# A change to a kernel

A Trainium2 kernel in Tile. Each change is traced through the code before it is run; then its result is given, and at the end why.

## The inputs

From the reference program:

~~~python
D_MODEL = 1024
BATCH = 1
SEQ = 2048
DEPTH = 1
MIX_WIDTH = D_MODEL
RWKV_WIDTH = MIX_WIDTH // 2
RWKV_HEAD_DIM = 64
RWKV_HEADS = RWKV_WIDTH // RWKV_HEAD_DIM
RWKV_DECAY_LORA = 64
RWKV_AAA_LORA = 64
RWKV_GATE_LORA = 128
RWKV_GN_EPS = 64e-5
GLA_WIDTH = MIX_WIDTH - RWKV_WIDTH
GLA_HEADS = 4
GLA_DV = GLA_WIDTH // GLA_HEADS
GLA_DK = GLA_DV // 2
GLA_KEY_WIDTH = GLA_HEADS * GLA_DK
GLA_GATE_LORA = 16
GLA_GATE_TEMP = 16.0
GLA_CHUNK = 64
CONV_WIDTH = 3
PLE_DIM = 256
D_FF = -(-8 * D_MODEL // (3 * 256)) * 256
NORM_EPS = 1e-6
RWKV_SPLITS = (RWKV_WIDTH, 2 * RWKV_WIDTH, 3 * RWKV_WIDTH,
               3 * RWKV_WIDTH + 2 * RWKV_DECAY_LORA,
               3 * RWKV_WIDTH + 2 * RWKV_DECAY_LORA + RWKV_AAA_LORA)
RWKV_IN_WIDTH = RWKV_SPLITS[-1] + RWKV_GATE_LORA
GLA_SPLITS = (2 * GLA_KEY_WIDTH + GLA_WIDTH, 2 * GLA_KEY_WIDTH + 2 * GLA_WIDTH)
GLA_IN_WIDTH = GLA_SPLITS[-1] + 2 * GLA_GATE_LORA
IN_WIDTH = RWKV_IN_WIDTH + GLA_IN_WIDTH
~~~

## The kernel

This version passes the check below. Parts that the changes do not touch are left out, as marked.

~~~python
from contextlib import ExitStack
import concourse.bass as bass
import concourse.tile as tile
from concourse import mybir
from concourse.masks import make_identity
F32 = mybir.dt.float32
F32R = mybir.dt.float32r
U8 = mybir.dt.uint8
BF16 = mybir.dt.bfloat16
AF = mybir.ActivationFunctionType
ALU = mybir.AluOpType
PSUM = bass.MemoryType.PSUM
DRAM = bass.MemoryType.DRAM
T = 2048
D = 1024
KT = 8
NQ = 4
TQ = 512
XW = TQ + 2
NB = (0, 256), (256, 258)
NFT = 27
DFF = 2816
NFF = DFF // 128
KAPPA = 0.6065306597126334
EPS = 1e-6
GN_EPS = 64e-5
FT_W, FT_AL, FT_G = 0, 1, 2
def ft_rkv(i, p):
    return 3 + 4 * i + p
FT_Q, FT_K, FT_V, FT_GG = 15, 17, 19, 23
PV_MU = 0
PV_W0 = 15
PV_A0 = 23
PV_KK = 27
PV_KA = 31
PV_RK = 35
PV_LNW = 39
PV_LNB = 43
PV_CONV = 47
PV_AB = 71
PV_GN = 75
PV_NF = 76
NPV = 84
ORDER = "h h p0 h p1 h p2 h h p3".split(), "p0 p1 h h p2 p3 h h".split()
POOLS = "c E yp sp bgp utp x psf psq psc".split()
GRAM_1 = (-1, 0, 2, 4)
CUT = {0: 12, 7: 8}
LAG, NW, NAD, AHEAD = 2, 2, 3, 2
class K:
    pass
def mm3(nc, out, ah, al, bh, bl, start, stop, **kw):
    nc.tensor.matmul(out, ah, bh, start=start, stop=False, **kw)
    nc.tensor.matmul(out, ah, bl, start=False, stop=False, **kw)
    nc.tensor.matmul(out, al, bh, start=False, stop=stop, **kw)
def setup(ctx, tc, k):
    nc = tc.nc
    c = ctx.enter_context(tc.tile_pool(name="const", bufs=1, reuse_waits="tile"))
    k.const = c
    k.ident = c.tile([128, 128], F32, name="ident")
    make_identity(nc, k.ident)
    k.pv = c.tile([128, NPV], F32, name="pv")
    nc.sync.dma_start(k.pv, k.a["pv"])
    k.dT = c.tile([128, 4, 2, 32], F32, name="dT")
def col(k, i, n=1):
    return k.pv[:, i:i + n]
def phase_a(ctx, ctr, ctb, tc, k):
    nc = tc.nc
    V, S, G = nc.vector, nc.scalar, nc.gpsimd
    opener = lambda ctx, **kw0: lambda name, bufs=1, **kw: ctx.enter_context(tc.tile_pool(name=name, bufs=bufs, reuse_waits="tile", **kw0, **kw))
# ... lines 70 to 86 left out
    mu1 = c.tile([128, 15], F32, name="mu1")
    V.tensor_scalar(mu1, col(k, PV_MU, 15), -1.0, 1.0, op0=ALU.mult, op1=ALU.add)
    muh = c.tile([128, 15], F32, name="muh")
    V.tensor_scalar(muh, col(k, PV_MU, 15), 0.5, None, op0=ALU.mult)
    w0h = c.tile([128, 8], F32, name="w0h")
    V.tensor_scalar(w0h, col(k, PV_W0, 8), 0.5, None, op0=ALU.mult)
    a0h = c.tile([128, 4], F32, name="a0h")
    V.tensor_scalar(a0h, col(k, PV_A0, 4), -0.5, None, op0=ALU.mult)
    kks = c.tile([128, 4], F32, name="kks")
    V.tensor_scalar(kks, col(k, PV_KK, 4), 0.7071067811865476, None, op0=ALU.mult)
    ka1 = c.tile([128, 4], F32, name="ka1")
    V.tensor_scalar(ka1, col(k, PV_KA, 4), -0.5, 1.0, op0=ALU.mult, op1=ALU.add)
    kah = c.tile([128, 4], F32, name="kah")
    V.tensor_scalar(kah, col(k, PV_KA, 4), -0.5, None, op0=ALU.mult)
    bo = cr.tile([128, 128], F32, name="bo")
# ... lines 102 to 104 left out
    m64 = cr.tile([128, TQ], BF16, name="m64")
    V.memset(m64, 1.0)
    V.memset(m64.rearrange("p (c t) -> p c t", t=64)[:, :, 0:1], 0.0)
    m128 = c.tile([128, TQ], BF16, name="m128")
# ... lines 109 to 112 left out
    sg16 = c.tile([128, 1], F32, name="sg16")
    V.memset(sg16[0:64], 0.0625)
    V.memset(sg16[64:128], -0.0625)
    nmix = c.tile([128, D], F32, name="nmix")
    nc.sync.dma_start(nmix, a["norm_mix_pre"].to_broadcast([128, D]))
    V.tensor_scalar(nmix, nmix, D ** 0.5, None, op0=ALU.mult)
    def stacked(parts, dst, low):
        raw = pp.tile([128, TQ], F32, tag="u", bufs=2, name="raw")
        for r, src in parts:
            nc.sync.dma_start(raw[r], src)
        rows = slice(0, parts[-1][0].stop)
        S.copy(dst[rows], raw[rows])
        for o, r in low:
            V.tensor_sub(o[r], raw[r], dst[r].bitcast(F32))
    R = lambda u, v: slice(32 * u, 32 * v)
    wup = [cr.tile([128, 512], F32R, name=f"wup{d}") for d in range(2)]
    wupl = cr.tile([128, 512], F32R, name="wupl")
    for d in range(2):
        src = a["w_up"][64 * d:64 * d + 64]
        stacked([(R(0, 2), src), (R(2, 4), src)], wup[d], [(wupl, R(2 * d, 2 * d + 2))])
    aup = cr.tile([128, 512], F32R, name="aup")
    aupl = cr.tile([64, 512], F32R, name="aupl")
    stacked([(R(0, 2), a["a_up"][0:64]), (R(2, 4), a["a_up"][0:64])], aup, [(aupl, R(0, 2))])
    aug = c.tile([96, 512], F32R, name="aug")
    stacked([(R(u, u + 1), a["a_up"][64:96]) for u in range(3)], aug, [(aug, R(2, 3))])
    gup = cr.tile([128, 512], F32, name="gup")
    nc.sync.dma_start(gup, a["g_up"])
    msk = c.tile([128, 6, 128], U8, name="msk")
    mk0 = c.tile([128, 128], BF16, name="mk0")
    mf = pp.tile([128, TQ], F32, tag="u", bufs=2, name="mf")[:, :128]
    mg = pp.tile([128, TQ], F32, tag="u", bufs=2, name="mg")[:, :128]
    LV = [64, 32, 16, 8, 4, 2, 1]
    prev = None
    for li, n in enumerate([128] + LV):
# ... lines 147 to 150 left out
        G.affine_select(v, v, pattern=[[-n, nb], [0, n]], compare_op=ALU.is_ge, fill=0.0, base=0, channel_multiplier=1)
        G.affine_select(v, v, pattern=[[n, nb], [0, n]], compare_op=ALU.is_gt, fill=0.0, base=n, channel_multiplier=-1)
        if li > 0:
            d = pp.tile([128, TQ], F32, tag="s", bufs=2, name="mdiff")[:, :128]
# ... lines 155 to 160 left out
    kz = [c.tile([128, TQ], F32, name=f"kz{li}") for li in range(7)]
    for li in range(7):
        G.memset(kz[li], 0.0)
    SF = c.tile([64, 4, 128], F32, name="SF")
    V.memset(SF, 0.0)
    def weights(ft, first):
        wh = wp.tile([128, KT, 128], F32R, tag="wh", name="wh")
        wl = wp.tile([128, KT, 128], F32R, tag="wl", name="wl")
# ... lines 169 to 173 left out
        for j in range(0, KT, n):
            wr = wp.tile([128, n, 128], F32, tag="wr", bufs=3, name="wr")
# ... lines 176 to 182 left out
    hal = [c.tile([128, KT, 6], F32R, name=f"hal{t}") for t in "hl"]
    def normed(src, n):
        xt = xtp.tile([128, D], F32, tag="xt", bufs=3, name="xt")
        for r, t in src:
            nc.sync.dma_start(xt[r], a["x"][t])
        st = xtp.tile([128, 2], F32, tag="st", bufs=4, name="st")
        for c in range(2):
            jk = ps.tile([128, 512], F32, tag="psz", name="jk")
            S.activation(jk[:n], xt[:n, 512 * c:512 * c + 512], AF.Square, accum_out=st[:n, c:c + 1])
        V.scalar_tensor_tensor(st[:n, 0:1], st[:n, 0:1], D * EPS, st[:n, 1:2], op0=ALU.add, op1=ALU.add)
        G.tensor_tensor(st[:n, 1:2], st[:n, 0:1], k.mhalf[:n], op=ALU.pow)
        V.scalar_tensor_tensor(xt[:n], xt[:n], st[:n, 1:2], nmix[:n], op0=ALU.mult, op1=ALU.mult)
        return xt
    def halo():
        xt = normed([(slice(2 * i, 2 * i + 2), slice(TQ * (i + 1) - 1, TQ * (i + 1) + 1)) for i in range(NQ - 1)], 6)
        pt = ps.tile([128, 512], F32, tag="psz", name="pt")
        for j in range(KT):
            nc.tensor.transpose(pt[:, 6 * j:6 * j + 6], xt[:6, j * 128:j * 128 + 128], k.ident[:6, :6])
        pv = pt[:, :6 * KT].rearrange("p (j t) -> p j t", t=6)
        S.copy(hal[0], pv)
        V.tensor_sub(hal[1], pv, hal[0].bitcast(F32))
    def make_xn(q):
# ... lines 205 to 208 left out
        x = [[xp.tile([128, KT, n], F32R, tag=f"x{t}{c}", bufs=1, name=f"x{t}{c}") for t in "hl"] for c, (_, n) in enumerate(NB)]
        for i in range(4):
            xt = ready[i] if i < 3 else tile_(i)
            for g in range(2):
                js = slice(4 * g, 4 * g + 4)
                pt = ps.tile([128, 512], F32, tag="psz", name="pt")
# ... lines 215 to 233 left out
    def zmat(ft, x, zp=zp):
        wh, wl = weights(ft, k.q == 0)
        z = zp.tile([128, XW], F32, tag="z", name="z")
        for (c0, n), (xh, xl) in zip(NB, x):
            pz = ps.tile([128, 512], F32, tag="psz", name="pz")
            for j in range(KT):
                mm3(nc, pz[:, :n], wh[:, j], wl[:, j], xh[:, j], xl[:, j], j == 0, j == KT - 1)
            S.copy(z[:, c0:c0 + n], pz[:, :n])
        return z
    def mixed(z, i, out):
        s = pp.tile([128, TQ], F32, tag="s", bufs=2, name="s")
        G.tensor_add(s, z[:, 0:TQ], z[:, 2:TQ + 2])
        V.tensor_scalar(out, z[:, 1:TQ + 1], mu1[:, i:i + 1], None, op0=ALU.mult)
        V.scalar_tensor_tensor(out, s, muh[:, i:i + 1], out, op0=ALU.mult, op1=ALU.add)
        return out
    def tokmajor(f, dst, pool, tag):
        pt = pool.tile([128, 512], F32, tag=tag, name="pt")
        for j in range(4):
            nc.tensor.transpose(pt[:, 128 * j:128 * j + 128], f[:, 128 * j:128 * j + 128], k.ident)
        S.copy(dst, pt)
    def lora(q, x):
        zt = lambda name: zp.tile([128, XW], F32, tag="z", name=name)[:, :TQ]
# ... lines 256 to 263 left out
        for d in range(2):
            o, w = R(2 * d, 2 * d + 2), R(2 - 2 * d, 4 - 2 * d)
            td = lp.tile([128, TQ], F32R, tag=f"tw{d}", name=f"tw{d}")
# ... lines 267 to 270 left out
        raw = zt("al")
# ... lines 272 to 276 left out
        ta = lp.tile([128, TQ], F32R, tag="al", name="ta")
# ... lines 278 to 280 left out
        tg = alp.tile([96, TQ], F32R, tag="al", name="tg")
# ... lines 282 to 284 left out
        sg = lp.tile([128, TQ], F32, tag="sg", name="sg")
        mixed(zmat(FT_G, x), 2, sg)
        S.activation(sg, sg, AF.Tanh, scale=0.5)
        V.tensor_scalar(sg, sg, 0.5, 0.5, op0=ALU.mult, op1=ALU.add)
        return ts, ta, sg, tg
    def rwkv_pair(q, p, x, lo):
# ... lines 291 to 293 left out
        t = lambda tag, bufs=1: pp.tile([128, TQ], F32, tag=tag, bufs=bufs, name=tag)
# ... lines 295 to 299 left out
        pg = ps2.tile([128, 512], F32, tag="ps2", name="pg")
# ... lines 301 to 311 left out
        pa = ps2.tile([128, 512], F32, tag="ps2", name="pa")
# ... lines 313 to 315 left out
        S.activation(ta, pa, AF.Tanh, bias=a0h[:, p:p + 1], scale=-0.5)
        sq = t("sq")
        S.activation(sq, kr, AF.Square, scale=col(k, PV_KK + p))
        pss = ps2.tile([128, 512], F32, tag="ps2", name="pss")
# ... lines 320 to 322 left out
        S.activation(sq, sq, AF.Exp, scale=-0.5)
# ... lines 324 to 334 left out
        V.scalar_tensor_tensor(rk[h0], r[h0], rks[h0], P1[h0], op0=ALU.mult, op1=ALU.mult)
        V.scalar_tensor_tensor(rk[h1], r[h1], rks[h1], P0[h1], op0=ALU.mult, op1=ALU.mult)
        pb = ps2.tile([128, 512], F32, tag="ps2", name="pb")
# ... lines 338 to 342 left out
        for d in range(2):
            pu = ps2.tile([128, 512], F32, tag="ps2", name="pu")
# ... lines 345 to 352 left out
            E = pp.tile([128, 8, 65], F32, tag="E", bufs=1, name="E")
# ... lines 354 to 358 left out
            st = pp.tile([128, 8, 2, 64], F32, tag="st", bufs=2, name="st")
# ... lines 360 to 362 left out
            st = pp.tile([128, 8, 2, 64], F32, tag="st", bufs=2, name="st")
# ... lines 364 to 366 left out
    def conv(z, i, out, eng):
        t = gp.tile([128, TQ], F32, tag="cv", bufs=1, name="cv")
        w = lambda j: col(k, PV_CONV + 8 * j + i)
        S.activation(t, z[:, 1:TQ + 1], AF.Identity, scale=w(1))
        V.scalar_tensor_tensor(t, z[:, 0:TQ], w(0), t, op0=ALU.mult, op1=ALU.add)
        V.scalar_tensor_tensor(t, z[:, 2:TQ + 2], w(2), t, op0=ALU.mult, op1=ALU.add)
        s = gp.tile([128, TQ], F32, tag="cs", bufs=1, name="cs")
        S.activation(s, t, AF.Tanh, scale=0.5)
        V.scalar_tensor_tensor(out, s, 1.0, t, op0=ALU.add, op1=ALU.mult)
    def gla(q, x, al):
        ts_ = slice(q * TQ, q * TQ + TQ)
        t = lambda tag, bufs=1, n=TQ: gp.tile([128, n], F32, tag=tag, bufs=bufs, name=tag)
        for i in range(2):
            ab = abp.tile([128, 2, TQ], F32, tag="ab", name="ab")
            bx = gp.tile([128, 2, TQ], F32, tag="bx", name="bx")
            for hh in range(2):
                h = 2 * i + hh
                pg = ps3.tile([128, 512], F32, tag="ps3", name="pgl")
# ... lines 385 to 419 left out
    def gla_head(q, h, b, q2, k2, vt):
        t = lambda tag, bufs=1: gp.tile([128, TQ], F32, tag=tag, bufs=bufs, name=tag)
        F_, B_ = slice(0, 64), slice(64, 128)
# ... lines 423 to 425 left out
        S.activation(qh, b, AF.Exp, scale=sg16)
# ... lines 427 to 431 left out
        S.activation(kh, kh, AF.Exp, scale=0.0625)
# ... lines 433 to 438 left out
        for li in (6, 0, 1, 2, 3, 4, 5):
            pl = ps3.tile([128, 512], F32, tag="ps3", name="pl")
# ... lines 441 to 471 left out
        po = ps3.tile([128, 512], F32, tag="ps3", name="po")
        pi = ps3.tile([128, 512], F32, tag="ps3", name="pi")
# ... lines 474 to 485 left out
        S.activation(ot, po, AF.Copy, scale=1.0 / 64.0)
# ... lines 487 to 493 left out
        lo = lora(q, x)
# ... lines 495 to 511 left out
def embeddings(k, p, ps):
    nc = k.nc
    wh = p.tile([128, 2, D], F32R, name="wph")
    wl = p.tile([128, 2, D], F32R, name="wpl")
    for j in range(2):
        raw = p.tile([128, D], F32, tag="et", bufs=2, name="wpr")
# ... lines 518 to 520 left out
    for i in range(T // 128):
        ts = slice(128 * i, 128 * i + 128)
        pr = p.tile([128, 256], F32, tag="pr", bufs=2, name="pr")
        nc.sync.dma_start(pr, k.a["p"][ts])
        pt = ps.tile([128, 512], F32, tag="pe", name="pte")
# ... lines 526 to 528 left out
        eh = p.tile([128, 2, 128], F32R, tag="eh", name="eh")
        el = p.tile([128, 2, 128], F32R, tag="el", name="el")
        nc.scalar.copy(eh, pv)
        nc.vector.tensor_sub(el, pv, eh.bitcast(F32))
        et = p.tile([128, D], F32, tag="et", bufs=2, name="et")
        for c in range(2):
            cs = slice(512 * c, 512 * c + 512)
            pe = ps.tile([128, 512], F32, tag="pe", name="pe_")
# ... lines 537 to 540 left out
def phase_b(ctx, ctr, tc, k):
    nc = tc.nc
    V, S, G = nc.vector, nc.scalar, nc.gpsimd
    opener = lambda ctx, **kw0: lambda name, bufs=1, **kw: ctx.enter_context(tc.tile_pool(name=name, bufs=bufs, reuse_waits="tile", **kw0, **kw))
# ... lines 545 to 548 left out
    k.sbt = np_.tile([128, 4, 128], F32, name="sbt")
    psg = poolr("psg", 2, space=PSUM)
    mask = k.mask
    HR = [slice(0, 64), slice(64, 128)]
# ... lines 553 to 555 left out
    FG = ((0, 1), (1, 0))
    def quad(u, d, q):
        return 4 * u.m + q if d == 0 else 7 - 4 * u.m - q
    def grams(u):
        u.lst = np_.tile([128, 32, 32], F32, tag="lst", name="lst")
        u.X = {}
        p = u.p
        for q in range(4):
            for d in range(2):
                c0 = 4 * quad(u, d, q)
                x = u.X[d, q] = xps[u.i % 2].tile([128, 4, 6, 64], F32, tag="x", name="x")
                ar = ip.tile([128, 4, 2, 64], F32, tag="ar", name="ar")
                nc.sync.dma_start(ar, k.d["ar"][p, d, :, c0:c0 + 4])
                bk = ip.tile([128, 4, 2, 64], F32, tag="bk", name="bk")
                nc.sync.dma_start(bk, k.d["bk"][p, d, :, c0:c0 + 4])
                pg = [psg.tile([128, 4, 2, 64], F32, tag="psg", name="pg") for _ in range(2)]
# ... lines 572 to 577 left out
                pt = psg.tile([128, 4, 2, 64], F32, tag="psg", name="pt")
# ... lines 579 to 586 left out
    def inverse(u):
        L = np_.tile([128, 32, 32], F32, tag="L", name="L")
        V.transpose(L, u.lst.rearrange("p c t -> p t c"))
        U = u.U = np_.tile([128, 32, 32], F32, tag="U", name="U")
        V.tensor_copy(U, L)
        tmp = np_.tile([128, 256], F32, tag="tmp", name="tmp")
        cut = CUT.get(u.i, 0)
        tmv = np_.tile([128, 256], F32, tag="tmv", name="tmv") if cut else None
# ... lines 595 to 604 left out
    def inverse2(u):
        ut = utp.tile([128, 32, 32], F32, tag="ut", name="ut")
        V.transpose(ut.rearrange("p c t -> p t c"), u.U)
        un = np_.tile([128, 32, 32], F32, tag="L", name="un")
        V.transpose(un.rearrange("p c s -> p s c"), u.U.rearrange("p t s -> p s t"))
        qs = np_.tile([128, 32, 32], F32, tag="U", name="qs")
        u.inv = (ut, un), qs
        for d in range(2):
            f, g = FG[d]
            pq = psq.tile([128, 16, 32], F32, tag="psq", name="pq")
# ... lines 615 to 619 left out
    def inverse3(u, half):
        ub = ubd[half]
        uts, qs = u.inv
        pq = psq.tile([128, 16, 32], F32, tag="psq", name="pq2")
# ... lines 624 to 636 left out
    def fetch_r(u, e):
        nonlocal ai
        d, c0 = e % 2, 4 * quad(u, e % 2, e // 2)
        u.ad[d, e // 2] = ad = adt[ai % len(adt)]
        ai += 1
        for h in range(2):
            nc.sync.dma_start(ad[HR[h], h, :, 1 - h, :], k.d["ar"][u.p, d, HR[h], c0:c0 + 4, 1, :])
    def fetch_a(u, e):
        d, c0 = e % 2, 4 * quad(u, e % 2, e // 2)
        for h in range(2):
            nc.sync.dma_start(u.X[d, e // 2][HR[h], :, cA[h], :], k.d["ar"][u.p, d, HR[h], c0:c0 + 4, 0, :])
    def values(u, d, q):
        c = quad(u, d, q)
        sv = SV[u.p, d, c] = sp.tile([128, 2, 4, 64], F32, tag=f"sv{d}", bufs=2, name="sv")
        nc.sync.dma_start(sv[64:128, 0], k.d["v"][2 * u.p, :, 4 * c:4 * c + 4])
        nc.sync.dma_start(sv[0:64, 1], k.d["v"][2 * u.p + 1, :, 4 * c:4 * c + 4])
        if u.m == 0 and q == 0:
            for h in range(2):
                V.memset(sv[HR[h], h, 3 * d], 0.0)
    def prod(u, s):
        nonlocal wi
        d, t = s % 2, s // 2
        q = t // 2
        j0 = 2 * (t % 2 ^ d)
        x = u.X[d, q]
        ub = ubd[q // 2]
        pt = ps.tile([128, 4, 128], F32, tag="ps", name="pt1")
        for j in range(2):
            nc.tensor.transpose(pt[:, j], x[:, j0 + j, 2:4, :], k.ident)
        t1 = sp.tile([128, 2, 128], F32, tag="t1", bufs=2, name="t1")
        S.copy(t1, pt[:, 0:2])
        for j in range(2):
            nc.tensor.matmul(pt[:, 2 + j], ub[:, 8 * d + 4 * (q % 2) + j0 + j], t1[:, j], start=True, stop=True)
        w = wpi[wi % NW]
        wi += 1
        for h in range(2):
            S.copy(w[HR[h], h], pt[HR[h], 2:4])
        ph = ps.tile([128, 2, 2, 128], F32, tag="ps", name="ph")
        for h in range(2):
            for j in range(2):
                nc.tensor.matmul(ph[:, h, j], w[:, h, j], x[:, j0 + j, 4 * h:4 * h + 2, :], start=True, stop=True)
        u.H[s] = Ht = sp.tile([128, 2, 2, 128], F32, tag="H", bufs=4, name="Ht")
        V.tensor_tensor(Ht, ph, u.ad[d, q][:, :, j0:j0 + 2].rearrange("p h c b t -> p h c (b t)"), op=ALU.add)
    def fin(u, s):
# ... lines 681 to 683 left out
        if t % 2 == 0:
            u.pf[d] = psf.tile([128, 2, 4, 64], F32, tag=f"pf{d}", name="pf")
# ... lines 686 to 697 left out
        if t % 2 == 1:
            gi = c // 2
            if (p, gi) not in Y:
                Y[p, gi] = yp.tile([128, 8, 64], F32, tag="y", bufs=6, name="y")
# ... lines 702 to 711 left out
    def groupnorm(p, gi, y):
        cs = slice(8 * gi, 8 * gi + 8)
        st = yp.tile([128, 8, 3], F32, tag="gst", bufs=2, name="gst")
# ... lines 715 to 717 left out
        sq = psq.tile([128, 8, 64], F32, tag="psq", name="sq")
# ... lines 719 to 722 left out
        rs = st[:, :, 2:3].to_broadcast([128, 8, 64])
# ... lines 724 to 728 left out
        yn = yp.tile([128, 8, 2, 64], F32, tag="yn", bufs=1, name="yn")
# ... lines 730 to 733 left out
        for h in range(2):
            bv = bgp.tile([128, 512], F32, tag="bvl", name="bvl")
            gg = bgp.tile([128, 512], F32, tag="ggl", name="ggl")
# ... lines 737 to 742 left out
    def features(pp, yn, bg, c0):
        v4 = lambda ap: ap.rearrange("p (j t) -> p j t", t=64)
        for b in range(2):
            pt = psq.tile([128, 4, 2, 64], F32, tag="psq", name="pty")
# ... lines 747 to 762 left out
    SV, Y = {}, {}
    def gram(i):
        next(units[i].gr)
# ... lines 766 to 777 left out
        elif n in sz:
# ... lines 779 to 782 left out
    def cleared(shape, name):
        t = c.tile(shape, F32, name=name)
        v = t.rearrange("p a b -> p (a b)") if len(shape) == 3 else t.rearrange("p a b c d -> p (a b c d)") if len(shape) == 5 else t.rearrange("p a b c -> p (a b c)")
        S.activation(v.rearrange("p (n t) -> p n t", t=128), k.ident.unsqueeze(1).to_broadcast([128, v.shape[-1] // 128, 128]), AF.Copy, scale=0.0)
        return t
    i64 = c.tile([128, 64], F32, name="i64")
# ... lines 789 to 816 left out
    steps = [(u, s) for u in units for s in range(16)]
    def ahead(f, u, e):
        if u.i + e // 8 < len(units):
            f(units[u.i + e // 8], e % 8)
# ... lines 821 to 858 left out
def gla_tail(k, yp, ip, ps):
    nc = k.nc
    V, S, G = nc.vector, nc.scalar, nc.gpsimd
    B_ = slice(64, 128)
    state = [None] * 4
    def step(q, h):
        qi = yp.tile([128, 2, 512], F32, tag="yn", name="qi")
        nc.sync.dma_start(qi[B_, 0], k.d["qb"][h, :, q * TQ:q * TQ + TQ])
        nc.sync.dma_start(qi[B_, 1].rearrange("p (j f) -> p j f", j=4), k.d["ib"][h, :, 4 * q:4 * q + 4])
        o = ip.tile([128, 4, 128], F32, tag="bvl", name="ol")
        nc.sync.dma_start(o, k.d["o"][q * TQ:q * TQ + TQ, 128 * h:128 * h + 128].rearrange("(j p) f -> p j f", p=128))
        sg = ip.tile([128, 512], F32, tag="ggl", name="sgl")
        nc.sync.dma_start(sg, k.d["sg"][128 * h:128 * h + 128, q * TQ:q * TQ + TQ])
        po = ps.tile([128, 4, 128], F32, tag="psg", name="po")
# ... lines 873 to 882 left out
        st = yp.tile([128, 8], F32, tag="stt", bufs=2, name="stt")
# ... lines 884 to 888 left out
        def late():
            pt = ps.tile([128, 4, 128], F32, tag="psg", name="pto")
            for j in range(4):
                nc.tensor.transpose(pt[:, j], o[:, j], k.ident)
            V.scalar_tensor_tensor(sg, pt.rearrange("p j t -> p (j t)"), k.gnh, sg, op0=ALU.mult, op1=ALU.mult)
            nc.sync.dma_start(k.d["y"][4 + h, :, q * TQ:q * TQ + TQ], sg)
        return late
    lag = []
    def run(q, h):
        if q is not None:
            lag.append(step(q, h))
        if len(lag) > (q is not None):
            lag.pop(0)()
    seq = [(q, h) for q in range(NQ - 1, -1, -1) for h in range(4)] + [(None, None)]
    return [(lambda a: lambda: run(*a))(a) for a in seq]
OPS = ("B11", "T2", "B21", "T3", "T1", "T4", "B22")
PAIRS = ((11, 10), (9, 8), (7, 6), (5, 4), (15, 14), (13, 12), (3, 2), (1, 0))
def split_into(nc, hi, lo, src, eng):
    nc.scalar.copy(hi, src)
    eng.tensor_sub(lo, src, hi.bitcast(F32))
def slots(pool, names):
    return {o: [[pool.tile([128, 2, 512], F32R, tag=f"{o}{j}{t}", bufs=1, name=f"{o}{t}") for t in "hl"] for j in range(2)] for o in names}
def row_quads(src, r0, n, j):
    return [src[r0 + j], src[r0 + n + j]]
def out_weights(ctx, tc, k):
    nc = tc.nc
    V, G = nc.vector, nc.gpsimd
    w = k.mvr = ctx.enter_context(tc.tile_pool(name="mvr", bufs=1, side="right", reuse_waits="tile"))
    with ExitStack() as c2:
        rp = c2.enter_context(tc.tile_pool(name="mvw", bufs=1, side="right", reuse_waits="tile"))
        mv = slots(w, OPS[:4])
        for j in range(4):
            raw = rp.tile([128, 2, 2, 512], F32, tag="raw", name="raww")
            for h, s in enumerate(row_quads(k.a["w_out"], 0, 4, j)):
                nc.sync.dma_start(raw[:, h].rearrange("p n f -> p (n f)"), s)
            to = lambda o: [t[:, j % 2] for t in mv[o][j // 2]]
            split_into(nc, *to("B11"), raw[:, 0, 0], G)
            split_into(nc, *to("B21"), raw[:, 1, 0], G)
            V.tensor_sub(raw[:, 0, 1], raw[:, 1, 1], raw[:, 0, 1])
            split_into(nc, *to("T3"), raw[:, 0, 1], G)
            V.tensor_add(raw[:, 1, 1], raw[:, 0, 1], raw[:, 0, 0])
            split_into(nc, *to("T2"), raw[:, 1, 1], G)
    return mv
def broadcast(k, pool, n, **kw):
    t = pool.tile([128, D], F32, name=n, **kw)
    k.nc.sync.dma_start(t, k.a[n].to_broadcast([128, D]))
    return t
def phase_c(ctx, tc, k, mv):
    nc = tc.nc
    V, S, G = nc.vector, nc.scalar, nc.gpsimd
    a = k.a
    pool = lambda name, bufs, **kw: ctx.enter_context(tc.tile_pool(name=name, bufs=bufs, reuse_waits="tile", **kw))
# ... lines 941 to 945 left out
    cp = pool("cc", 9)
    rs = pool("rs", 4)
    bp = pool("bc", 1)
    psB = pool("psB", 2, space=PSUM)
    psC = pool("psC", 2, space=PSUM)
    pst = pool("pst", 2, space=PSUM)
    psA = k.psA
    mv = dict(mv)
    mv.update(slots(sl, OPS[4:]))
    def rest_of_first():
        for j in range(4):
            raw = rp.tile([128, 2, 2, 512], F32, tag="raw", name="raww")
            for h, s in enumerate(row_quads(a["w_out"], 0, 4, j)):
                nc.sync.dma_start(raw[:, h].rearrange("p n f -> p (n f)"), s)
            to = lambda o: [t[:, j % 2] for t in mv[o][j // 2]]
            V.tensor_sub(raw[:, 0, 1], raw[:, 0, 1], raw[:, 0, 0])
            split_into(nc, *to("T1"), raw[:, 0, 1], V)
            V.tensor_sub(raw[:, 1, 0], raw[:, 1, 0], raw[:, 1, 1])
            V.tensor_add(raw[:, 1, 0], raw[:, 1, 0], raw[:, 0, 1])
            split_into(nc, *to("T4"), raw[:, 1, 0], G)
            split_into(nc, *to("B22"), raw[:, 1, 1], G)
    def sums(e, src, r0, n, j):
        raw = rp.tile([128, 2, 2, 512], F32, tag="raw", name="rawt")
        for h, s in enumerate(row_quads(src, r0, n, j)):
            nc.sync.dma_start(raw[:, h].rearrange("p n f -> p (n f)"), s)
        t3 = tp.tile([128, 512], F32, tag="s1", name="t3")
        G.tensor_sub(t3, raw[:, 1, 1], raw[:, 0, 1])
        G.tensor_sub(raw[:, 0, 1], raw[:, 0, 1], raw[:, 0, 0])
        G.tensor_add(raw[:, 0, 0], t3, raw[:, 0, 0])
        G.tensor_sub(raw[:, 1, 0], raw[:, 1, 0], raw[:, 0, 0])
        for i, t in enumerate((raw[:, 0, 1], raw[:, 0, 0], t3, raw[:, 1, 0])):
            nc.sync.dma_start(k.d["mt"][e, i, :, j], t)
    def moving(e, src, r0, n):
        new = {}
        for i, o in enumerate(OPS):
            pool = w if o in OPS[:4] else sl
            new[o] = []
            for b in range(0, n, 2):
                m = min(2, n - b)
                raw = cp.tile([128, 2, 512], F32, tag="t", name="rawm")[:, :m]
                if o[0] == "B":
                    r, c = r0 + n * (o[1] == "2") + b, 512 * (o[2] == "2")
                    nc.sync.dma_start(raw, src[r:r + m, :, c:c + 512].rearrange("j p f -> p j f"))
                else:
                    nc.sync.dma_start(raw, k.d["mt"][e, int(o[1]) - 1, :, b:b + m])
                hl = [pool.tile([128, 2, 512], F32R, tag=f"{o}{b // 2}{t}", bufs=1, name=f"{o}{t}")[:, :m] for t in "hl"]
                split_into(nc, *hl, raw, (V, G)[b // 2])
                new[o].append(hl)
        mv.clear()
        mv.update(new)
    w = k.mvr
    def load(parts, n):
        raw = rp.tile([128, 2, 2, 4, 128], F32, tag="raw", name="raws")
        for m, p in enumerate(parts):
            if n == 4:
                nc.sync.dma_start(raw[:, m].rearrange("p k j f -> p (k j) f"), p)
            else:
                for h in range(2):
                    nc.sync.dma_start(raw[:, m, h, :n], p[:, n * h:n * h + n])
        return raw
    def stationary(raw, n):
        A = lambda m, h: raw[:, m, h, :n]
        t = lambda tag: tp.tile([128, 4, 128], F32, tag=tag, name=tag)[:, :n]
        out = {}
        def put(o, src, eng):
            hl = out[o] = [sp.tile([128, 4, 128], F32R, tag="s" + x, name="s" + x)[:, :n] for x in "hl"]
            split_into(nc, *hl, src, eng)
        s1 = t("s1")
        V.tensor_add(s1, A(1, 0), A(1, 1))
        put(1, A(0, 0), G)
        V.tensor_sub(A(1, 0), A(0, 0), A(1, 0))
        V.tensor_sub(A(0, 0), s1, A(0, 0))
        put(6, A(0, 0), G)
        put(2, A(0, 1), G)
        put(7, A(1, 0), G)
        put(5, s1, V)
        put(4, A(1, 1), V)
        V.tensor_sub(A(0, 1), A(0, 1), A(0, 0))
        put(3, A(0, 1), G)
        return out
    late = []
    def products(st, n, t):
        def prod(bank, p, o, first):
            sh, s_l = st[p]
            for j in range(n):
                mm3(nc, bank, sh[:, j], s_l[:, j], mv[o][j // 2][0][:, j % 2], mv[o][j // 2][1][:, j % 2], first and j == 0, j == n - 1, skip_group_check=not first)
        A = psA.tile([128, 512], F32, tag="pA", name="pA")
        B = psB.tile([128, 512], F32, tag="pB", name="pB")
        C = psC.tile([128, 512], F32, tag="pC", name="pC")
        u = lambda tag: up.tile([128, 512], F32, tag=tag, name=tag)
        prod(A, 1, "B11", True)
        p1 = u("p1")
        S.copy(p1, A)
        prod(B, 6, "T2", True)
        u2 = u("u2")
        V.tensor_add(u2, B, p1)
        prod(A, 2, "B21", False)
        prod(B, 7, "T3", False)
        u3 = u("u3")
        V.tensor_add(u3, B, p1)
        while late and late[0][0] <= t:
            late.pop(0)[1]()
        prod(C, 5, "T1", True)
        c = [cp.tile([128, D], F32, tag="t", name="c") for _ in range(2)]
        V.tensor_add(c[1][:, 512:], C, u3)
        prod(B, 4, "T4", False)
        V.tensor_add(c[1][:, :512], B, p1)
        prod(C, 3, "B22", False)
        V.tensor_add(c[0][:, 512:], C, u2)
        return A, c
    def root(parts):
        st = rs.tile([128, 4], F32, tag="st", name="st")
        for i in range(2):
            jk = pst.tile([128, 512], F32, tag="pt", name="jk")
            S.activation(jk, parts[i], AF.Square, accum_out=st[:, i:i + 1])
        V.tensor_add(st[:, 2:3], st[:, 0:1], st[:, 1:2])
        V.tensor_scalar(st[:, 2:3], st[:, 2:3], 1.0 / D, EPS, op0=ALU.mult, op1=ALU.add)
        G.tensor_tensor(st[:, 3:4], st[:, 2:3], k.mhalf, op=ALU.pow)
        return st[:, 3:4]
    halves = lambda t: [t[:, :512], t[:, 512:]]
    def residual(c, r, x, out):
        V.scalar_tensor_tensor(out, c, r, x, op0=ALU.mult, op1=ALU.add)
    def transposed(x, dst, scale):
        xv = x.rearrange("p (k t) -> p k t", t=128)
        for g in range(2):
            pt = pst.tile([128, 4, 128], F32, tag="pt", name="pt")
            for j in range(4):
                nc.tensor.transpose(pt[:, j], xv[:, 4 * g + j], k.ident)
            if scale:
                V.tensor_tensor(xv[:, 4 * g:4 * g + 4], pt, col(k, PV_NF + 4 * g, 4).unsqueeze(2).to_broadcast([128, 4, 128]), op=ALU.mult)
            else:
                S.copy(xv[:, 4 * g:4 * g + 4], pt)
        nc.sync.dma_start(dst, xv)
    def xtile(src):
        x = cp.tile([128, D], F32, tag="t", name="x")
        nc.sync.dma_start(x, src)
        return x
    rows = lambda name, i: (k.d[name] if name in k.d else a[name])[128 * i:128 * i + 128]
    def post_out(t, c_, A, c):
        x = [None, None]
        for m in (1, 0):
            i = PAIRS[c_][m]
            x[m] = xtile(rows("x", i))
            r = root([A, c[0][:, 512:]] if m == 0 else halves(c[1]))
            if m == 0:
                V.tensor_mul(c[0][:, :512], A, k.norm[:, :512])
                G.tensor_mul(c[0][:, 512:], c[0][:, 512:], k.norm[:, 512:])
            else:
                G.tensor_mul(c[1], c[1], k.norm)
            residual(c[m], r, x[m], c[m])
            nc.sync.dma_start(rows("h", i), c[m])
            r = root(halves(c[m]))
            S.activation(x[m], c[m], AF.Copy, scale=r)
        def turn():
            for m in (1, 0):
                q = 512 * m + 128 * (c_ % 4)
                transposed(x[m], k.d["hT"][c_ // 4, :, :, q:q + 128].rearrange("k p t -> p k t"), True)
        late.append((t + 2, turn))
    gate = []
    def post_gate(A, c):
        S.activation(c[1], c[1], AF.Silu)
        S.activation(c[0][:, :512], A, AF.Silu)
        S.activation(c[0][:, 512:], c[0][:, 512:], AF.Silu)
        gate[:] = c
    def post_up(blk, fp, A, c):
        V.tensor_mul(c[0][:, :512], A, gate[0][:, :512])
        V.tensor_mul(c[0][:, 512:], c[0][:, 512:], gate[0][:, 512:])
        G.tensor_mul(c[1], c[1], gate[1])
        for m in range(2):
            for n in range(2):
                nc.sync.dma_start(k.d["hid"][4 * blk:4 * blk + 4, :, n, 2 * fp + m].rearrange("c p t -> p c t"), c[m][:, 512 * n:512 * n + 512].rearrange("p (c t) -> p c t", t=128))
    def post_down(t, g, c_, A, c):
        x = [xtile(k.d["f"][c_, m]) for m in range(2)] if g else None
        if g == 0:
            S.copy(c[0][:, :512], A)
        else:
            G.tensor_add(c[1], c[1], x[1])
            V.tensor_add(c[0][:, :512], A, x[0][:, :512])
            V.tensor_add(c[0][:, 512:], c[0][:, 512:], x[0][:, 512:])
        if g < 2:
            for m in (1, 0):
                nc.sync.dma_start(k.d["f"][c_, m], c[m])
            return
        for m in (1, 0):
            i = PAIRS[c_][m]
            nc.sync.dma_start(x[m], rows("h", i))
            r = root(halves(c[m]))
            G.tensor_mul(c[m], c[m], k.norm)
            residual(c[m], r, x[m], x[m])
            nc.sync.dma_start(rows("h2", i), x[m])
        def turn():
            for m in (1, 0):
                transposed(x[m], k.d["h2T"][c_, :, m], False)
        late.append((t + 2, turn))
    def post_ple(c_, A, c):
        for m in (1, 0):
            i = PAIRS[c_][m]
            x = xtile(rows("e", i))
            if m == 0:
                V.tensor_add(c[0][:, :512], A, k.pgb[:, :512])
                V.tensor_add(c[0][:, 512:], c[0][:, 512:], k.pgb[:, 512:])
            else:
                G.tensor_add(c[1], c[1], k.pgb)
            S.activation(c[m], c[m], AF.Sigmoid)
            V.tensor_mul(c[m], c[m], x)
            nc.sync.dma_start(x, rows("h2", i))
            r = root(halves(c[m]))
            G.tensor_mul(c[m], c[m], k.norm)
            residual(c[m], r, x, c[m])
            nc.sync.dma_start(k.out[128 * i:128 * i + 128], c[m])
    class Epoch:
        pass
    def epoch(src, r0, n, parts, post):
        e = Epoch()
        e.src, e.r0, e.n, e.parts, e.post = src, r0, n, parts, post
        return e
    tok = lambda c_, m: slice(128 * PAIRS[c_][m], 128 * PAIRS[c_][m] + 128)
    E = [epoch(a["w_out"], 0, 4, [lambda c_=c_: [k.d["y"][:, :, tok(c_, m)].rearrange("k p t -> p k t") for m in range(2)] for c_ in range(8)],
# ... lines 1164 to 1167 left out
    for g in range(3):
        n = 4 if g < 2 else 3
        E.append(epoch(a["ffn_down"], 8 * g, n, [lambda c_=c_, g=g, n=n: [k.d["hid"][c_, :, m, 8 * g:8 * g + 2 * n] for m in range(2)] for c_ in range(8)],
                       [(lambda t, A, c, c_=c_, g=g: post_down(t, g, c_, A, c)) for c_ in range(8)]))
    E.append(epoch(a["ple_gate"], 0, 4, [lambda c_=c_: [k.d["h2T"][c_, :, m] for m in range(2)] for c_ in range(8)],
                   [(lambda t, A, c, c_=c_: post_ple(c_, A, c)) for c_ in range(8)]))
    NORM = {0: "norm_mix_post", 3: "norm_ffn_post", 6: "norm_ple"}
    steps = [(e, i) for e in range(len(E)) for i in range(len(E[e].parts))]
    SUMS = {0: (5, 6, 6, 7)}
    def prepare(t):
        if t >= len(steps):
            return None
        e, i = steps[t]
        return stationary(load(E[e].parts[i](), E[e].n), E[e].n)
    st = prepare(0)
    rest_of_first()
    for t, (e, i) in enumerate(steps):
        ep = E[e]
        if i == 0 and e in NORM:
            k.norm = broadcast(k, bp, NORM[e], tag="norm")
            if e == len(E) - 1:
                k.pgb = broadcast(k, cp, "ple_gate_b", tag="t")
        nx = prepare(t + 1)
        A, c = products(st, ep.n, t)
# ... lines 1192 to 1200 left out
        st = nx
def consts(tc, k):
    nc = k.nc = tc.nc
    k.mhalf = k.const.tile([128, 1], F32, name="mhalf")
    nc.vector.memset(k.mhalf, -0.5)
    k.one = k.const.tile([128, 1], F32, name="one")
    nc.vector.memset(k.one, 1.0)
    k.gnh = k.const.tile([128, 1], F32, name="gnh")
    nc.vector.tensor_scalar(k.gnh, col(k, PV_GN), 0.5, None, op0=ALU.mult)
    k.dec = k.const.tile([128, 4, 16], F32, name="dec")
    k.mask = []
    for d in range(2):
        m = k.const.tile([128, 2, 64], BF16, name=f"gm{d}")
# ... lines 1214 to 1220 left out
DR = {
# ... lines 1222 to 1225 left out
def host_layout(I):
    import numpy as np
    f = lambda n: np.asarray(I[n])[0]
    A = {}
# ... lines 1230 to 1237 left out
    cp = lambda v: list(v.reshape(-1, 128))
# ... lines 1239 to 1259 left out
        A[n] = np.ascontiguousarray(f(n).reshape(8, 128, NFF, 128).transpose(2, 1, 0, 3))
# ... lines 1261 to 1265 left out
        A[n] = f(n).reshape(1, D)
    return A
def body(tc, k):
    with ExitStack() as ctx:
        setup(ctx, tc, k)
        consts(tc, k)
        dp = ctx.enter_context(tc.tile_pool(name="dram", bufs=1, reuse_waits="tile", space=DRAM))
        k.d = {n: dp.tile(list(s), F32, name="d_" + n) for n, s in DR.items()}
        k.ws = dp.tile([2, NFT, 128, KT, 128], F32, name="d_ws")
# ... lines 1275 to 1288 left out
        k.psA = ctx.enter_context(tc.tile_pool(name="psA", bufs=2, side="right", reuse_waits="tile", space=PSUM))
        mv = out_weights(ctx, tc, k)
# ... lines 1291 to 1293 left out
def kernel(**inputs):
# ... lines 1295 to 1297 left out
    A = host_layout(inputs)
    nc = _bacc.Bacc("TRN2", target_bir_lowering=False, num_devices=1)
    k = K()
    k.a = {n: nc.dram_tensor("in_" + n, v.shape, mybir.dt.from_np(v.dtype), kind="ExternalInput").ap() for n, v in A.items()}
    k.out = nc.dram_tensor("out_0", (T, D), F32, kind="ExternalOutput").ap()
# ... lines 1303 to 1307 left out
~~~

## The check

Each version is built for the chip and then run in the instruction-level simulator with its race detector on. The run must end, and the outputs must be finite and agree with the reference within bounds. A version can fail by a data race, a semaphore race, a deadlock, NaN or inf, wrong values, a read of memory that it has not written, or a refusal by the build. The simulator fills memory that was never written with NaN and refuses most reads of bytes that still belong to an earlier tile. Tile gives a tile its slot at its first write; tiles of one tag take their slots in the order in which the code first writes them, while other ready work may be reordered; a deadlock over slots is found when the kernel is built.

## Change 1, to the kernel above

~~~diff
--- before.py
+++ after.py
@@ -903,9 +903,9 @@
     return [(lambda a: lambda: run(*a))(a) for a in seq]
 OPS = ("B11", "T2", "B21", "T3", "T1", "T4", "B22")
 PAIRS = ((11, 10), (9, 8), (7, 6), (5, 4), (15, 14), (13, 12), (3, 2), (1, 0))
-def split_into(nc, hi, lo, src, eng):
+def split_into(nc, hi, lo, src):
     nc.scalar.copy(hi, src)
-    eng.tensor_sub(lo, src, hi.bitcast(F32))
+    nc.vector.tensor_sub(lo, src, hi.bitcast(F32))
 def slots(pool, names):
     return {o: [[pool.tile([128, 2, 512], F32R, tag=f"{o}{j}{t}", bufs=1, name=f"{o}{t}") for t in "hl"] for j in range(2)] for o in names}
 def row_quads(src, r0, n, j):
@@ -922,12 +922,12 @@
             for h, s in enumerate(row_quads(k.a["w_out"], 0, 4, j)):
                 nc.sync.dma_start(raw[:, h].rearrange("p n f -> p (n f)"), s)
             to = lambda o: [t[:, j % 2] for t in mv[o][j // 2]]
-            split_into(nc, *to("B11"), raw[:, 0, 0], G)
-            split_into(nc, *to("B21"), raw[:, 1, 0], G)
+            split_into(nc, *to("B11"), raw[:, 0, 0])
+            split_into(nc, *to("B21"), raw[:, 1, 0])
             V.tensor_sub(raw[:, 0, 1], raw[:, 1, 1], raw[:, 0, 1])
-            split_into(nc, *to("T3"), raw[:, 0, 1], G)
+            split_into(nc, *to("T3"), raw[:, 0, 1])
             V.tensor_add(raw[:, 1, 1], raw[:, 0, 1], raw[:, 0, 0])
-            split_into(nc, *to("T2"), raw[:, 1, 1], G)
+            split_into(nc, *to("T2"), raw[:, 1, 1])
     return mv
 def broadcast(k, pool, n, **kw):
     t = pool.tile([128, D], F32, name=n, **kw)
@@ -959,20 +959,20 @@
                 nc.sync.dma_start(raw[:, h].rearrange("p n f -> p (n f)"), s)
             to = lambda o: [t[:, j % 2] for t in mv[o][j // 2]]
             V.tensor_sub(raw[:, 0, 1], raw[:, 0, 1], raw[:, 0, 0])
-            split_into(nc, *to("T1"), raw[:, 0, 1], V)
+            split_into(nc, *to("T1"), raw[:, 0, 1])
             V.tensor_sub(raw[:, 1, 0], raw[:, 1, 0], raw[:, 1, 1])
             V.tensor_add(raw[:, 1, 0], raw[:, 1, 0], raw[:, 0, 1])
-            split_into(nc, *to("T4"), raw[:, 1, 0], G)
-            split_into(nc, *to("B22"), raw[:, 1, 1], G)
+            split_into(nc, *to("T4"), raw[:, 1, 0])
+            split_into(nc, *to("B22"), raw[:, 1, 1])
     def sums(e, src, r0, n, j):
         raw = rp.tile([128, 2, 2, 512], F32, tag="raw", name="rawt")
         for h, s in enumerate(row_quads(src, r0, n, j)):
             nc.sync.dma_start(raw[:, h].rearrange("p n f -> p (n f)"), s)
         t3 = tp.tile([128, 512], F32, tag="s1", name="t3")
-        G.tensor_sub(t3, raw[:, 1, 1], raw[:, 0, 1])
-        G.tensor_sub(raw[:, 0, 1], raw[:, 0, 1], raw[:, 0, 0])
-        G.tensor_add(raw[:, 0, 0], t3, raw[:, 0, 0])
-        G.tensor_sub(raw[:, 1, 0], raw[:, 1, 0], raw[:, 0, 0])
+        V.tensor_sub(t3, raw[:, 1, 1], raw[:, 0, 1])
+        V.tensor_sub(raw[:, 0, 1], raw[:, 0, 1], raw[:, 0, 0])
+        V.tensor_add(raw[:, 0, 0], t3, raw[:, 0, 0])
+        V.tensor_sub(raw[:, 1, 0], raw[:, 1, 0], raw[:, 0, 0])
         for i, t in enumerate((raw[:, 0, 1], raw[:, 0, 0], t3, raw[:, 1, 0])):
             nc.sync.dma_start(k.d["mt"][e, i, :, j], t)
     def moving(e, src, r0, n):
@@ -989,7 +989,7 @@
                 else:
                     nc.sync.dma_start(raw, k.d["mt"][e, int(o[1]) - 1, :, b:b + m])
                 hl = [pool.tile([128, 2, 512], F32R, tag=f"{o}{b // 2}{t}", bufs=1, name=f"{o}{t}")[:, :m] for t in "hl"]
-                split_into(nc, *hl, raw, (V, G)[b // 2])
+                split_into(nc, *hl, raw)
                 new[o].append(hl)
         mv.clear()
         mv.update(new)
@@ -1007,28 +1007,31 @@
         A = lambda m, h: raw[:, m, h, :n]
         t = lambda tag: tp.tile([128, 4, 128], F32, tag=tag, name=tag)[:, :n]
         out = {}
-        def put(o, src, eng):
+        def put(o, src):
             hl = out[o] = [sp.tile([128, 4, 128], F32R, tag="s" + x, name="s" + x)[:, :n] for x in "hl"]
-            split_into(nc, *hl, src, eng)
+            split_into(nc, *hl, src)
         s1 = t("s1")
         V.tensor_add(s1, A(1, 0), A(1, 1))
-        put(1, A(0, 0), G)
+        put(1, A(0, 0))
         V.tensor_sub(A(1, 0), A(0, 0), A(1, 0))
         V.tensor_sub(A(0, 0), s1, A(0, 0))
-        put(6, A(0, 0), G)
-        put(2, A(0, 1), G)
-        put(7, A(1, 0), G)
-        put(5, s1, V)
-        put(4, A(1, 1), V)
+        put(6, A(0, 0))
+        put(2, A(0, 1))
+        put(7, A(1, 0))
+        put(5, s1)
+        put(4, A(1, 1))
         V.tensor_sub(A(0, 1), A(0, 1), A(0, 0))
-        put(3, A(0, 1), G)
+        put(3, A(0, 1))
         return out
     late = []
     def products(st, n, t):
         def prod(bank, p, o, first):
             sh, s_l = st[p]
+            if first and k.bias and bank is not B:
+                k.bias(bank, int(bank is C))
+                first = False
             for j in range(n):
-                mm3(nc, bank, sh[:, j], s_l[:, j], mv[o][j // 2][0][:, j % 2], mv[o][j // 2][1][:, j % 2], first and j == 0, j == n - 1, skip_group_check=not first)
+                mm3(nc, bank, sh[:, j], s_l[:, j], mv[o][j // 2][0][:, j % 2], mv[o][j // 2][1][:, j % 2], first and j == 0, j == n - 1, skip_group_check=True)
         A = psA.tile([128, 512], F32, tag="pA", name="pA")
         B = psB.tile([128, 512], F32, tag="pB", name="pB")
         C = psC.tile([128, 512], F32, tag="pC", name="pC")
@@ -1053,25 +1056,28 @@
         prod(C, 3, "B22", False)
         V.tensor_add(c[0][:, 512:], C, u2)
         return A, c
-    def root(parts):
+    def root(c):
         st = rs.tile([128, 4], F32, tag="st", name="st")
         for i in range(2):
             jk = pst.tile([128, 512], F32, tag="pt", name="jk")
-            S.activation(jk, parts[i], AF.Square, accum_out=st[:, i:i + 1])
-        V.tensor_add(st[:, 2:3], st[:, 0:1], st[:, 1:2])
-        V.tensor_scalar(st[:, 2:3], st[:, 2:3], 1.0 / D, EPS, op0=ALU.mult, op1=ALU.add)
+            S.activation(jk, c[:, 512 * i:512 * i + 512], AF.Square, accum_out=st[:, i:i + 1])
+        G.tensor_add(st[:, 2:3], st[:, 0:1], st[:, 1:2])
+        G.tensor_scalar(st[:, 2:3], st[:, 2:3], 1.0 / D, EPS, op0=ALU.mult, op1=ALU.add)
         G.tensor_tensor(st[:, 3:4], st[:, 2:3], k.mhalf, op=ALU.pow)
         return st[:, 3:4]
-    halves = lambda t: [t[:, :512], t[:, 512:]]
     def residual(c, r, x, out):
-        V.scalar_tensor_tensor(out, c, r, x, op0=ALU.mult, op1=ALU.add)
+        V.scalar_tensor_tensor(c, c, r, k.norm, op0=ALU.mult, op1=ALU.mult)
+        V.tensor_add(out, c, x)
     def transposed(x, dst, scale):
         xv = x.rearrange("p (k t) -> p k t", t=128)
         for g in range(2):
             pt = pst.tile([128, 4, 128], F32, tag="pt", name="pt")
             for j in range(4):
                 nc.tensor.transpose(pt[:, j], xv[:, 4 * g + j], k.ident)
-            if scale:
+            if scale and g == 0:
+                for j in range(4):
+                    S.activation(xv[:, j], pt[:, j], AF.Copy, scale=col(k, PV_NF + j))
+            elif scale:
                 V.tensor_tensor(xv[:, 4 * g:4 * g + 4], pt, col(k, PV_NF + 4 * g, 4).unsqueeze(2).to_broadcast([128, 4, 128]), op=ALU.mult)
             else:
                 S.copy(xv[:, 4 * g:4 * g + 4], pt)
@@ -1083,19 +1089,13 @@
     rows = lambda name, i: (k.d[name] if name in k.d else a[name])[128 * i:128 * i + 128]
     def post_out(t, c_, A, c):
         x = [None, None]
+        S.copy(c[0][:, :512], A)
         for m in (1, 0):
             i = PAIRS[c_][m]
             x[m] = xtile(rows("x", i))
-            r = root([A, c[0][:, 512:]] if m == 0 else halves(c[1]))
-            if m == 0:
-                V.tensor_mul(c[0][:, :512], A, k.norm[:, :512])
-                G.tensor_mul(c[0][:, 512:], c[0][:, 512:], k.norm[:, 512:])
-            else:
-                G.tensor_mul(c[1], c[1], k.norm)
-            residual(c[m], r, x[m], c[m])
+            residual(c[m], root(c[m]), x[m], c[m])
             nc.sync.dma_start(rows("h", i), c[m])
-            r = root(halves(c[m]))
-            S.activation(x[m], c[m], AF.Copy, scale=r)
+            S.activation(x[m], c[m], AF.Copy, scale=root(c[m]))
         def turn():
             for m in (1, 0):
                 q = 512 * m + 128 * (c_ % 4)
@@ -1103,23 +1103,23 @@
         late.append((t + 2, turn))
     gate = []
     def post_gate(A, c):
+        S.activation(c[0][:, :512], A, AF.Silu)
         S.activation(c[1], c[1], AF.Silu)
-        S.activation(c[0][:, :512], A, AF.Silu)
         S.activation(c[0][:, 512:], c[0][:, 512:], AF.Silu)
         gate[:] = c
     def post_up(blk, fp, A, c):
+        V.tensor_mul(c[1], c[1], gate[1])
         V.tensor_mul(c[0][:, :512], A, gate[0][:, :512])
         V.tensor_mul(c[0][:, 512:], c[0][:, 512:], gate[0][:, 512:])
-        G.tensor_mul(c[1], c[1], gate[1])
-        for m in range(2):
+        for m in (1, 0):
             for n in range(2):
                 nc.sync.dma_start(k.d["hid"][4 * blk:4 * blk + 4, :, n, 2 * fp + m].rearrange("c p t -> p c t"), c[m][:, 512 * n:512 * n + 512].rearrange("p (c t) -> p c t", t=128))
     def post_down(t, g, c_, A, c):
-        x = [xtile(k.d["f"][c_, m]) for m in range(2)] if g else None
         if g == 0:
             S.copy(c[0][:, :512], A)
         else:
-            G.tensor_add(c[1], c[1], x[1])
+            x = [xtile(k.d["f"][c_, m]) for m in range(2)]
+            V.tensor_add(c[1], c[1], x[1])
             V.tensor_add(c[0][:, :512], A, x[0][:, :512])
             V.tensor_add(c[0][:, 512:], c[0][:, 512:], x[0][:, 512:])
         if g < 2:
@@ -1129,29 +1129,36 @@
         for m in (1, 0):
             i = PAIRS[c_][m]
             nc.sync.dma_start(x[m], rows("h", i))
-            r = root(halves(c[m]))
-            G.tensor_mul(c[m], c[m], k.norm)
-            residual(c[m], r, x[m], x[m])
+            residual(c[m], root(c[m]), x[m], x[m])
             nc.sync.dma_start(rows("h2", i), x[m])
         def turn():
             for m in (1, 0):
                 transposed(x[m], k.d["h2T"][c_, :, m], False)
         late.append((t + 2, turn))
+    def bias(b):
+        raw = broadcast(k, cp, b, tag="t")
+        V.tensor_sub(raw[:, 512:], raw[:, 512:], raw[:, :512])
+        v = raw.rearrange("p (c f) -> p c f", f=512)
+        mvb = cp.tile([128, 2, 512], F32R, tag="t", name="mvb")
+        V.memset(mvb.bitcast(F32), 0.0)
+        st = bp.tile([128, 128], F32R, name="one1")
+        V.memset(st.bitcast(F32), 0.0)
+        for o in (0, 32):
+            r = slice(o, o + 1)
+            V.memset(st[r].bitcast(F32), 1.0)
+            S.copy(mvb[r], v[r])
+        V.tensor_sub(mvb[r], v[r], mvb[r].bitcast(F32))
+        return lambda bank, i: nc.tensor.matmul(bank, st, mvb[:, i], start=True, stop=False, skip_group_check=True)
     def post_ple(c_, A, c):
+        S.activation(c[0][:, :512], A, AF.Sigmoid)
         for m in (1, 0):
             i = PAIRS[c_][m]
             x = xtile(rows("e", i))
-            if m == 0:
-                V.tensor_add(c[0][:, :512], A, k.pgb[:, :512])
-                V.tensor_add(c[0][:, 512:], c[0][:, 512:], k.pgb[:, 512:])
-            else:
-                G.tensor_add(c[1], c[1], k.pgb)
-            S.activation(c[m], c[m], AF.Sigmoid)
+            o = c[m] if m else c[m][:, 512:]
+            S.activation(o, o, AF.Sigmoid)
             V.tensor_mul(c[m], c[m], x)
             nc.sync.dma_start(x, rows("h2", i))
-            r = root(halves(c[m]))
-            G.tensor_mul(c[m], c[m], k.norm)
-            residual(c[m], r, x, c[m])
+            residual(c[m], root(c[m]), x, c[m])
             nc.sync.dma_start(k.out[128 * i:128 * i + 128], c[m])
     class Epoch:
         pass
@@ -1165,9 +1172,8 @@
     for blk in range(2):
         E.append(epoch(k.d["hT"][blk], 0, 4, [lambda i=i: [a[("ffn_gate", "ffn_up")[i % 2]][2 * (i // 2) + m] for m in range(2)] for i in range(NFF)],
                        [(lambda t, A, c, i=i, blk=blk: post_up(blk, i // 2, A, c) if i % 2 else post_gate(A, c)) for i in range(NFF)]))
-    for g in range(3):
-        n = 4 if g < 2 else 3
-        E.append(epoch(a["ffn_down"], 8 * g, n, [lambda c_=c_, g=g, n=n: [k.d["hid"][c_, :, m, 8 * g:8 * g + 2 * n] for m in range(2)] for c_ in range(8)],
+    for g, (n, r0) in enumerate(((3, 0), (4, 6), (4, 14))):
+        E.append(epoch(a["ffn_down"], r0, n, [lambda c_=c_, r0=r0, n=n: [k.d["hid"][c_, :, m, r0:r0 + 2 * n] for m in range(2)] for c_ in range(8)],
                        [(lambda t, A, c, c_=c_, g=g: post_down(t, g, c_, A, c)) for c_ in range(8)]))
     E.append(epoch(a["ple_gate"], 0, 4, [lambda c_=c_: [k.d["h2T"][c_, :, m] for m in range(2)] for c_ in range(8)],
                    [(lambda t, A, c, c_=c_: post_ple(c_, A, c)) for c_ in range(8)]))
@@ -1179,6 +1185,7 @@
             return None
         e, i = steps[t]
         return stationary(load(E[e].parts[i](), E[e].n), E[e].n)
+    k.bias = None
     st = prepare(0)
     rest_of_first()
     for t, (e, i) in enumerate(steps):
@@ -1186,7 +1193,7 @@
         if i == 0 and e in NORM:
             k.norm = broadcast(k, bp, NORM[e], tag="norm")
             if e == len(E) - 1:
-                k.pgb = broadcast(k, cp, "ple_gate_b", tag="t")
+                k.bias = bias("ple_gate_b")
         nx = prepare(t + 1)
         A, c = products(st, ep.n, t)
         ep.post[i](t, A, c)
~~~

### Trace

1. Hunks in order.
- `split_into` loses `eng`; the low part is always on `nc.vector`. `out_weights`, `rest_of_first`, `moving` and `put` follow.
- `sums`: four Pool operations move to Vector; same `raw` slices and `t3`.
- `products.prod`: when `k.bias` is set, a bias matmul opens banks A and C; `skip_group_check=True` throughout.
- `root(c)` takes a whole tile; its small sums move to Pool. `residual` applies `k.norm`.
- `transposed`: group 0 is scaled by four ScalarE copies.
- `post_out`, `post_gate`, `post_up`, `post_down` and `post_ple` are adapted.
- New `bias(b)`: `raw` and `mvb` in `cp` tag "t", `one1` in `bp`.
- Down epochs become (n, r0) = (3,0), (4,6), (4,14); `k.pgb` becomes `k.bias`.

2. Signatures. The printed calls of `split_into` now pass four arguments: `split_into(nc, *hl, src)`, `split_into(nc, *hl, raw)` and the eight in the weight routines. `halves` is gone and each printed `root` call passes `c[m]`. `k.bias = None` runs before any `products`, so the test in `prod` always finds the name. The unprinted lines 1192 to 1200 hold the calls of `sums` and `moving`, whose signatures do not change.

3. Vector in place of Pool. In `sums`, `t3 = raw11 - raw01` comes first, then `raw01 -= raw00`, then `raw00 = t3 + raw00`, then `raw10 -= raw00`: operands and order are unchanged, everything is SBUF F32, and every input starts at partition 0. The different-quadrant hazard of VectorE does not arise. In `stationary`, `put(1, A(0, 0))` reads `A(0,0)` before `V.tensor_sub(A(0, 0), s1, A(0, 0))`. Its hi copy is on ScalarE, so the later write is a cross-engine write after read, on a tracked tile; Tile adds the wait.

4. Does the bias algebra hold? Call the bias halves bL and bR. `raw[:, 512:]` becomes bR − bL, so `v[:, 0]` = bL and `v[:, 1]` = bR − bL.
- A opens with `k.bias(bank, 0)`: A = bL + P1, and `p1` copies that.
- B opens without bias: `u2 = B + p1` carries bL, `u3` carries bL.
- C opens with index 1: C = (bR − bL) + P5. `c[1][:, 512:] = C + u3` carries bR.
- `c[1][:, :512] = B + p1` carries bL.
- After `prod(C, 3, "B22", False)` the bank keeps its bias, so `c[0][:, 512:] = C + u2` carries bR.
- A ends as bL + P1 + P2, read by `S.activation(c[0][:, :512], A, AF.Sigmoid)`.
All four quarters get their bias exactly once.

5. The PSUM bits. The bias matmul has `start=True` over [128, 512], the full bank and all four quadrants. `first = False` follows, so the first product matmul has `start=False` and adds. The Trainium skill's PSUM page says a first_mm matmul clears the bank's bits, overwrites and sets them, and a matmul without it accumulates where they are set. B satisfies `bank is not B` as false, so `first and j == 0` still gives it a start. With `k.bias` None, A and C start as before. `skip_group_check=True` changes a check, not the start flags. No group in one of these banks opens while another in it is unfinished: the bias matmul is directly followed by its own products in `prod`.

6. Who writes the operands of the bias matmul? `mvb` [128,2,512] is wholly zeroed, then rows 0 and 32 get `S.copy(mvb[r], v[r])`. After the loop `r` is `slice(32, 33)`, so `V.tensor_sub(mvb[r], v[r], mvb[r].bitcast(F32))` makes row 32 the low part: v − hi, both inputs starting at partition 32. `st` [128,128] is zeroed and rows 0 and 32 set to 1. The contraction gives hi + lo on every output partition. Nothing unwritten is read; partition starts 0 and 32 are quadrant starts. `raw` is filled on 128 partitions by the broadcast DMA.

7. Legality of the F32R operands. Stationary is 128 columns, moving 512, output one bank. The data rows of `mvb` are produced as F32R by ScalarE and VectorE. The constants are written through a F32 view, with 0.0 and 1.0, which any shortened mantissa holds exactly. Could a builder check want F32R producers? The Trainium skill does not say, and no printed line shows such a check, so a small residue remains here.

8. Slots of `cp` tag "t", nine of 4 KiB. `mvb` is 2·512·4 = 4096 bytes, equal to `[128, D]` F32. At the start of the last epoch the pending `turn` closures hold x of steps t0−2 and t0−1: four tiles. `raw` and `mvb` make six. In `products` the turn due at t0 is issued before `c` is taken, leaving two x, `mvb`, perhaps `raw`, and two `c`: six. `post_ple` adds two x: eight at most. `raw` ends after the subtract and needs nothing from later steps. `mvb` is held for eight steps, as `k.pgb` had been; a middle step needs `mvb`, two `c`, two x, with room for the previous step's. No slot cycle appears.

9. Space. `one1` adds 512 bytes per partition in `bp`. Pools at lines 941 to 945 are left out, so no total can be formed; the growth is small.

10. `root` and `residual`. In `post_out`, `S.copy(c[0][:, :512], A)` precedes `root(c[0])`, so all 1024 columns exist. Arguments evaluate first, so the statistic reads c before `V.scalar_tensor_tensor(c, c, r, k.norm, ...)` multiplies it. Then `V.tensor_add(out, c, x)` gives c·r·norm + x, equal to the old result. In `post_out` the second `root(c[m])` reads the residual, as before. Pool touches `st` and `k.mhalf`, both in SBUF, not `jk`, so its lack of PSUM access is not met. `k.norm` is loaded at epochs 0, 3 and 6, exactly the epochs up to whose callers (0, 5, 6) `residual` runs with the right vector.

11. `transposed`. For g = 0, j = 0..3 uses `col(k, PV_NF + j)`; g = 1 uses columns PV_NF+4..7. Every K tile is scaled once. The four copies read one pt bank on ScalarE alone, after the transposes on PE; Tile serializes that pair of engines.

12. `post_down`. For g = 0 `x` is not created, and the function returns in `if g < 2` before any use. For g = 2, x is created and reused for `h`. In `post_ple`, m = 1 applies Sigmoid to all of `c[1]`; m = 0 only to `c[0][:, 512:]`, the left half having had it already. In `post_up`, gate products cover the same elements.

13. Down epochs. Rows: 0–5, 6–13, 14–21; 22 = NFF, each once. For n = 3, `row_quads` pairs 0,1,2 with 3,4,5, and `load` fetches `p[:, 0:3]` and `p[:, 3:6]` of `hid[..., 0:6]`: consistent. `moving` with n = 3 makes m = 2 then m = 1, and `prod` reads only j = 0..2. Later n = 4 writes all of its tiles. Is hid ready? c_ = 0 belongs to block 0, complete by then; c_ = 4 is loaded well after epoch 2 was issued, and DRAM tiles are tracked. The first group writes `f`, the later ones read it: g order is unchanged. The unseen `sums` loop has met both 3 and 4 in the old order; it is not guessed at further.

14. Weighing. No fault follows from the printed lines. The riskiest new access is the bias matmul into A and C; `first = False` together with `start=True` in the lambda closes it, and step 4 closes its values. Residual risks are the F32-view constants and 512 bytes of space. The forecast is that the version passes.

Verdict before the run: it passes the check (chance of passing: 77 in 100).

### Result

The version passed the check. It also gave the right result on a Trainium2 chip.

## Why change 1 passed

A near version was refused by the build:

~~~text
AssertionError: Activation output 0 (jk_21040): the access pattern [[512, 128], [0, 2], [1, 512]] ([step, count] pairs, steps in elements) names some elements more than once. No semaphore wait can go between two writes of one instruction, and bass does not define which of them stays (an accumulating DMA loses additions). Name each element once, or split the instruction into several, each waiting for the one before to complete.
  line 1197, in phase_c: ep.post[i](t, A, c)
  line 1169, in <lambda>: [(lambda t, A, c, c_=c_: post_out(t, c_, A, c)) for c_ in range(8)])]
  line 1094, in post_out: residual(c[m], root(c[m]), x[m], c[m])
[cut]
~~~

From that version to this one:

~~~diff
--- before.py
+++ after.py
@@ -1058,10 +1058,12 @@
         return A, c
     def root(c):
-        st = rs.tile([128, 3], F32, tag="st", name="st")
-        jk = pst.tile([128, 512], F32, tag="pt", name="jk").unsqueeze(1).to_broadcast([128, 2, 512])
-        S.activation(jk, c.rearrange("p (h f) -> p h f", h=2), AF.Square, accum_out=st[:, 0:1])
-        G.tensor_scalar(st[:, 1:2], st[:, 0:1], 1.0 / D, EPS, op0=ALU.mult, op1=ALU.add)
-        G.tensor_tensor(st[:, 2:3], st[:, 1:2], k.mhalf, op=ALU.pow)
-        return st[:, 2:3]
+        st = rs.tile([128, 4], F32, tag="st", name="st")
+        for i in range(2):
+            jk = pst.tile([128, 512], F32, tag="pt", name="jk")
+            S.activation(jk, c[:, 512 * i:512 * i + 512], AF.Square, accum_out=st[:, i:i + 1])
+        G.tensor_add(st[:, 2:3], st[:, 0:1], st[:, 1:2])
+        G.tensor_scalar(st[:, 2:3], st[:, 2:3], 1.0 / D, EPS, op0=ALU.mult, op1=ALU.add)
+        G.tensor_tensor(st[:, 3:4], st[:, 2:3], k.mhalf, op=ALU.pow)
+        return st[:, 3:4]
     def residual(c, r, x, out):
         V.scalar_tensor_tensor(c, c, r, k.norm, op0=ALU.mult, op1=ALU.mult)
~~~

The line that could most easily have gone wrong is the output of the Square activation in `root`. It needs 1024 squares per row for the sum, but its scratch tile `jk` is `[128, 512]` F32, 2048 bytes, one PSUM bank.

The near version made one activation over all 1024 by writing through `.unsqueeze(1).to_broadcast([128, 2, 512])`. The message prints that output as `[[512, 128], [0, 2], [1, 512]]`: a step of 0 with a count of 2, so each of the 512 elements is named twice, and the build refuses. The rule comes from the message; the Trainium skill's DMA page states a similar rule for DMA destinations only.

This version loops `for i in range(2)`, takes a fresh `jk` each time and writes `S.activation(jk, c[:, 512 * i:512 * i + 512], AF.Square, accum_out=st[:, i:i + 1])`. Each output names 512 distinct elements. The two sums go to columns 0 and 1 of `st`, and `G.tensor_add(st[:, 2:3], st[:, 0:1], st[:, 1:2])` joins them, so all 1024 squares count.

The new bias also holds: `start=True` covers the whole bank, then `first = False` lets the products add. Row 0 carries the high part and row 32 the low part.

The trace in hindsight. The forecast was right. Steps 4, 5 and 6 decided it: they close the bias values, the bank's accumulation and the operand writes, and they recount correctly. Step 2 is false: "the eight in the weight routines" should be seven, four in `out_weights` and three in `rest_of_first`. Step 10 checked which engine touches `st` and `jk` but did not ask whether the activation output names an element twice, the fault of the near version. The run settles step 7's doubt over F32R constants written through an F32 view, and step 9's over the 512 bytes. Step 13 left the `sums` loop open as unprinted; the passing run shows no fault there. Step 9 formed no total because the pools were left out.

To carry over. When a change merges or splits an activation whose output is only scratch, check that its output pattern names each element once: a broadcast with step 0 on an output is refused by the build.
